# A change to a kernel

A Trainium2 kernel in raw Bass. Each change is traced through the code before it is run; then its result is given, and at the end why.

## The inputs

From the reference program:

~~~python
D_MODEL = 1024
BATCH = 1
SEQ = 128
DEPTH = 1
DEC_BATCH = 1
DEC_SEQ = 512
PAST_LEN = 256
GRID_W = 64
CONV_WIDTH = 512
CONV_K = 3
NA_HEADS = 8
NA_HEAD_DIM = 64
NA_WIDTH = NA_HEADS * NA_HEAD_DIM
WIN_H = 8
WIN_W = 16
COL_BLOCK = 16
COL_BAND = 32
PEER_HEADS = 8
PEER_KEY_DIM = 256
N_KEYS = 128
N_EXPERTS = N_KEYS * N_KEYS
PEER_TOPK = 16
PEER_BLOCK = 128
LN_EPS = 1e-5
NEG_INF = -1e30
ALPHA = (2 * DEPTH) ** 0.25
BETA = (8 * DEPTH) ** -0.25
IN_COLS = 3 * CONV_WIDTH + 3 * NA_WIDTH + 2 * D_MODEL
IN_SPLITS = (CONV_WIDTH, 2 * CONV_WIDTH, 3 * CONV_WIDTH,
             3 * CONV_WIDTH + NA_WIDTH, 3 * CONV_WIDTH + 2 * NA_WIDTH,
             3 * CONV_WIDTH + 3 * NA_WIDTH, 3 * CONV_WIDTH + 3 * NA_WIDTH + D_MODEL)
kernel_name = "hybrid_flow_shortconv_natten_peer_step"
_drawn_inputs = setup_inputs
def setup_inputs(seed: int = 0) -> dict:
    key = jax.random.key(seed)
    ks = jax.random.split(key, 24)
    def nrm(k, shape, s):
        return jax.random.normal(k, shape, jnp.float32) * s
    cache_shape = (DEC_BATCH, DEPTH, PAST_LEN, NA_HEADS, NA_HEAD_DIM)
    return {
        'x_prompt': nrm(ks[0], (BATCH, SEQ, D_MODEL), 1.0),
        'x_sample': nrm(ks[1], (DEC_BATCH, DEC_SEQ, D_MODEL), 1.0),
        'cache_k': nrm(ks[2], cache_shape, 1.0),
        'cache_v': nrm(ks[3], cache_shape, 1.0),
        'c': nrm(ks[4], (DEC_BATCH, D_MODEL), 1.0),
        'c_ctx': nrm(ks[5], (D_MODEL,), 1.0),
        'w_ada': nrm(ks[6], (DEPTH, D_MODEL, 6 * D_MODEL), 0.5 * D_MODEL ** -0.5),
        'b_ada': nrm(ks[7], (DEPTH, 6 * D_MODEL), 0.02),
        'w_in': nrm(ks[8], (DEPTH, D_MODEL, IN_COLS), D_MODEL ** -0.5),
        'conv_w': nrm(ks[9], (DEPTH, CONV_K, CONV_WIDTH), CONV_K ** -0.5),
        'w_conv_out': nrm(ks[10], (DEPTH, CONV_WIDTH, D_MODEL), CONV_WIDTH ** -0.5),
        'w_na_out': nrm(ks[11], (DEPTH, NA_WIDTH, D_MODEL), NA_WIDTH ** -0.5),
        'rpb': nrm(ks[12], (DEPTH, NA_HEADS, 2 * WIN_H - 1, 2 * WIN_W - 1), 0.1),
        'w_o': nrm(ks[13], (DEPTH, D_MODEL, D_MODEL), BETA * D_MODEL ** -0.5),
        'ln1_g': 1.0 + nrm(ks[14], (DEPTH, D_MODEL), 0.02),
        'ln1_b': nrm(ks[15], (DEPTH, D_MODEL), 0.02),
        'w_query': nrm(ks[16], (DEPTH, D_MODEL, PEER_HEADS * PEER_KEY_DIM), D_MODEL ** -0.5),
        'sub_keys': nrm(ks[17], (DEPTH, PEER_HEADS, 2, N_KEYS, PEER_KEY_DIM // 2), (PEER_KEY_DIM // 2) ** -0.5),
        'expert_u': nrm(ks[18], (DEPTH, N_EXPERTS, D_MODEL), D_MODEL ** -0.5),
        'expert_v': nrm(ks[19], (DEPTH, N_EXPERTS, D_MODEL), BETA),
        'ln2_g': 1.0 + nrm(ks[20], (DEPTH, D_MODEL), 0.02),
        'ln2_b': nrm(ks[21], (DEPTH, D_MODEL), 0.02),
    }
def setup_inputs(seed=0):
    import zlib
    import numpy as np
    out = dict(_drawn_inputs(seed))
    spreads = {}
    factors = {'cache_k': 7.762, 'cache_v': 6.773, 'rpb': 64.0, 'ln2_g': 8.702, 'ln2_b': 8.108}
    for name, (base, spread) in spreads.items():
        noise = np.random.default_rng([zlib.crc32(name.encode()), seed]).standard_normal(out[name].shape)
        drawn = base * np.exp(spread * noise) if base else spread * noise
        out[name] = __import__('jax').numpy.asarray(drawn.astype(out[name].dtype))
    for name, factor in factors.items():
        out[name] = (out[name] * factor).astype(out[name].dtype)
    return out
~~~

## The kernel

This version passes the check below. Parts that the changes do not touch are left out, as marked.

~~~python
from contextlib import ExitStack
import numpy as np
import concourse.bass as bass
from concourse import mybir
ALU = mybir.AluOpType
ACT = mybir.ActivationFunctionType
AX = mybir.AxisListType.X
F32 = mybir.dt.float32
U32 = mybir.dt.uint32
P = 128
D = 1024
KD = D // P
CTX, LAT = 128, 512
NT = CTX + LAT
TILES = NT // P
SECTIONS = ((0, CTX), (CTX, LAT))
GRID_W, ROWS = 64, 8
PAST = 256
HEADS, HD = 8, 64
WIN_W, COL_BLOCK, COL_BAND = 16, 16, 32
WIDE = COL_BLOCK + COL_BAND
BLOCKS = GRID_W // COL_BLOCK
RPB_H, RPB_W = 15, 31
PEER_HEADS, TOPK, NKEYS = 8, 16, 128
HK = PEER_HEADS * TOPK
CAND = TOPK * TOPK
GROUP = 8
GROUPS = HK // GROUP
SCALE = HD ** -0.5
ALPHA = 2.0 ** 0.25
EPS = 1e-5
NEG = -1e30
LOWEST = -3.0e38
HALF = 512
MERGE = ("gconv", "gna", "branch")
WSLOTS = 3
SUMMED_LATE = (3, 4)
QUAD = P // 4
LAG = 2
BAND_START = [min(max(j * COL_BLOCK - WIN_W // 2, 0), GRID_W - COL_BAND) for j in range(BLOCKS)]
MASK_OF = [0, 1, 1, 2]
def window_mask():
    m = np.zeros((P, 3, COL_BAND), np.float32)
    for j in (0, 1, 3):
        for p in range(P):
            q = j * COL_BLOCK + p % COL_BLOCK
            start = min(max(q - WIN_W // 2, 0), GRID_W - WIN_W)
            cols = BAND_START[j] + np.arange(COL_BAND)
            m[p, MASK_OF[j], (cols < start) | (cols >= start + WIN_W)] = NEG
    return m.reshape(P, 3 * COL_BAND)
def weight_loads():
    loads = [("ada", g) for g in range(4)]
    for n, g in enumerate(PROJ):
        loads.append(("in", g))
        if n < 4:
            loads += [("ada", 4 + 2 * n), ("ada", 5 + 2 * n)]
    loads.append(("in", 5))
    for s in range(2):
        for hf in range(2):
            loads += [("gconv", s, hf), ("gna", s, hf), ("branch", s, hf)]
        loads += [("out", s, 0), ("out", s, 1)]
        loads += [("query", s, g) for g in range(4)]
    return loads
PROJ = (0, 2, 1, 3, 4)
def mod_adds(g):
    return g + 1 if g < 4 else g + 2
def units():
    out = [("ctx", b, 0, 0) for b in range(2)]
    out += [("lat", hp, j, par) for hp in range(HEADS // 2) for j in range(BLOCKS) for par in range(2)]
    return out
UNITS = units()
NU = len(UNITS)
def exps_upto(n):
    return 4 * (n + 1) if n < 2 else 8 + (n - 1)
def outputs_upto(n):
    return n + 1 if n < 2 else 2 + (n - 1) // 2
def out_block(n):
    return n if n < 2 else 2 + (n - 2) // 2
def backbone(nc, x_prompt, x_sample, xT, ck_T, cache_v, c_T, w_ada, b_ada, w_in, convw_T, w_conv_out,
             w_na_out, rpb_rows, w_o, ln1_g, ln1_b, w_query, sub_keys_T, expert_u, expert_v, ln2_g, ln2_b,
             ident_in, mask_in, iota_in, pickrow_in,
             y_prompt, y_sample, new_k, new_v):
    mods_d = nc.dram_tensor("mods_d", (2, 6 * D), F32, kind="Internal").ap()
    x1_d = nc.dram_tensor("x1_d", (NT, D), F32, kind="Internal").ap()
    u2_d = nc.dram_tensor("u2_d", (NT, D), F32, kind="Internal").ap()
    def rows(prompt, sample, e):
        return prompt[0] if e == 0 else sample[0, (e - 1) * P:e * P, :]
    with ExitStack() as ctx:
        def sem(name):
            return ctx.enter_context(nc.semaphore(name))
        arena = ctx.enter_context(nc.sbuf_tensor("arena", [P, 53184], F32))
        psum = ctx.enter_context(nc.psum_tensor("psum", [P, 8 * HALF], F32))
        def bank(b, n=1):
            return psum[:, b * HALF:(b + n) * HALF]
        def at(off, *shape):
            n = int(np.prod(shape))
            v = arena[:, off:off + n]
            if len(shape) == 2:
                v = v.rearrange("p (a b) -> p a b", b=shape[1])
            if len(shape) == 3:
                v = v.rearrange("p (a b c) -> p a b c", b=shape[1], c=shape[2])
            return v
        W = [at(4096 * i, KD, HALF) for i in range(WSLOTS)] + [at(31744, KD, HALF)]
        UR = [at(12288 + 1024 * i, D) for i in range(GROUP)]
        UT = at(20480, KD, NT)
        Aq, Bk, Cy = at(25600, 4, NT), at(28160, 4, NT), at(30720, 4, NT)
        YNA = [at(33280, 4, CTX), at(33792, 4, LAT)]
        CT = at(33280, 4, NT)
        VB = at(35840, 2 * BLOCKS, HALF)
        MODS = at(35840, 6 * D)[0:2, :]
        CK = at(39936, 4, PAST)
        CV = at(40960, 2, HALF)
        WB = at(41984, HEADS, ROWS, WIDE)
        SK = at(45056, 2 * PEER_HEADS, NKEYS)
        V = at(17408, TILES, HALF)
        KTOK = at(19968, HALF)
        S = [[at(12288 + HALF * i, HALF) for i in range(2)], [at(8192 + HALF * i, HALF) for i in range(3)]]
        PT = [[at(13312 + HALF * i, HALF) for i in range(2)], [at(10240 + HALF * i, HALF) for i in range(2)]]
        PRM = [[at(12288 + 1024 * i, D) for i in range(5)],
               [at(35840 + 1024 * i, D) for i in range(5)]]
        XB = [at(17408, D), at(43008, D)]
        SG = [at(35328, 2, CTX), at(44032, 2, LAT)]
        MT = [at(33792, KD, CTX), at(25600, KD, LAT)]
        QT = [[at(o + 4 * P * i, 4, P) for i in range(2)] for o in (34816, 25600)]
        XR = [at(18432, D)] + [at(40960 + 1024 * (e % 2), D) for e in range(1, TILES)]
        U2 = [at(19456, D)] + [at(29696 + 1024 * (e % 2), D) for e in range(1, TILES)]
        CANDS = [at(12288 if e == 0 else 29696, PEER_HEADS, CAND) for e in range(TILES)]
        EQ = [at(14336 if e == 0 else 40960, PEER_HEADS, CAND) for e in range(TILES)]
        LATE = {e: at(35840 + 2048 * i, 4, HALF) for i, e in enumerate(SUMMED_LATE)}
        VR = [UR] + [[at(1024 * i, D) for i in range(GROUP)]] * (TILES - 1)
# ... lines 131 to 133 left out
        YR = [at(33792 + 1024 * i, D) for i in range(2)]
        small = [47104]
        def keep(*shape):
            v = at(small[0], *shape)
            small[0] += int(np.prod(shape))
            return v
        VAL = [keep(2 * PEER_HEADS * TOPK)] + [at(27648 + 256 * i, 2 * PEER_HEADS * TOPK) for i in range(TILES - 1)]
        IDXS = [keep(2 * PEER_HEADS * TOPK).bitcast(U32)] + [at(28672 + 256 * i, 2 * PEER_HEADS * TOPK).bitcast(U32)
                                                             for i in range(TILES - 1)]
        SW = keep(4, NKEYS)
        IDN, ZERO, PICKROW = keep(P), keep(HALF), keep(QUAD, QUAD)
        IDXF = keep(2 * PEER_HEADS * TOPK)
        EID, EIDF = [keep(HK).bitcast(U32) for _ in range(2)], [keep(HK) for _ in range(2)]
        EIDT = [keep(P).bitcast(U32) for _ in range(2)]
        WT = [keep(P) for _ in range(2)]
        GATE, WTOK, DOTS = [keep(HK) for _ in range(2)], keep(HK), [keep(HK) for _ in range(2)]
        WCOL = [keep(4, QUAD), keep(4, QUAD)]
        DOT, NUM = keep(GROUP), [keep(GROUP).bitcast(U32) for _ in range(2)]
        MODT, CONVW, MASK, IOTA = keep(16, 2), keep(4, 3), keep(3, COL_BAND), keep(TOPK)
        CT2, SIL = keep(KD, 2), keep(KD, 2)
        NMAX, RSUM, RINV = keep(3, 4), keep(3, 4), keep(3, 4)
        STAT, MV, RSTD = keep(12), keep(2), keep(2)
        SMAX, TOPS, GSUM = keep(HK), keep(PEER_HEADS, TOPK), keep(PEER_HEADS)
        POS, PA, AF, BF = keep(HK).bitcast(U32), keep(HK).bitcast(U32), keep(HK), keep(HK)
        assert small[0] <= 53184, small[0]
        w_land = [sem(f"w_land{i}") for i in range(WSLOTS + 1)]
        part_land = [[sem(f"{kind}_land{c}") for c in range(4)] for kind in MERGE]
        consts_in, x_in, bias_in, ctx_in = sem("consts_in"), sem("x_in"), sem("bias_in"), sem("ctx_in")
        bada_in, keys_in = sem("bada_in"), sem("keys_in")
        silu_step, ada_done, mod_added, modt_done, modt_ready = (
            sem("silu_step"), sem("ada_done"), sem("mod_added"), sem("modt_done"), sem("modt_ready"))
        u_ready, mods_out = sem("u_ready"), sem("mods_out")
        proj_done, proj_out, conv_step = sem("proj_done"), sem("proj_out"), sem("conv_step")
# ... lines 167 to 190 left out
        loads = weight_loads()
        slot_of, before, last, counts, landed = {}, {}, {}, [0] * (WSLOTS + 1), {}
        for n, key in enumerate(loads):
# ... lines 194 to 201 left out
        def freed_by(key):
            kind = key[0]
            if kind == "ada":
                return ada_done, key[1] + 1
            if kind == "in":
                return proj_done, 4 * (PROJ.index(key[1]) + 1) if key[1] != 5 else 20 + TILES
            if kind in MERGE:
                return merge_done if kind == "branch" else gates_done, 8 * key[1] + 4 * key[2] + 4
            if kind == "out":
                return wo_done, 1 if key[1] == 0 else TILES
            return q_done, key[2] + 1
        def weights(pe, key):
            pe.wait_ge(w_land[slot_of[key]], landed[key])
            return W[slot_of[key]]
        def merge_weights(pe, kind, s, hf, c):
            if hf == 0:
                return weights(pe, (kind, s, 0))
            pe.wait_ge(part_land[MERGE.index(kind)][c], (32 if kind == "branch" else 16) * (s + 1))
            return W[slot_of[kind, s, 1]]
        def s_buf(n):
            return S[0][n] if n < 2 else S[1][n % 3]
        def pt_buf(n):
            return PT[0][n] if n < 2 else PT[1][n % 2]
        def w_cols(w, c0, n=HALF):
            return w[:, c0:c0 + n].rearrange("(k p) n -> p k n", p=P)
        def all_stored(eng):
            for i in range(2):
                eng.wait_ge(store_out[i], 32 * len(range(i, TILES, 2)))
# ... lines 230 to 232 left out
            def load_u2(e):
                if e >= 3:
                    sp.wait_ge(u_free, HK * (e - 1) + GROUP)
                sp.dma_start(U2B[e], u2_d[e * P:(e + 1) * P, :]).then_inc(u2_in[e % 2], 16)
# ... lines 237 to 276 left out
            def load_x1(e):
                if e >= 2:
                    sp.wait_ge(fin_step, FIN * (e - 1))
                sp.dma_start(X1B[e % 2], x1_d[e * P:(e + 1) * P, :]).then_inc(x1_in[e % 2], 16)
            def second_gate(s):
                sp.dma_start(PRM2[0], mods_d[s:s + 1, 5 * D:6 * D].partition_broadcast(P)).then_inc(prm2_in, 16)
            def store_y(e):
                sp.wait_ge(fin_step, FIN * (e + 1))
                sp.dma_start(rows(y_prompt, y_sample, e), YR[e % 2]).then_inc(y_out[e % 2], 16)
# ... lines 286 to 305 left out
            sp.wait_ge(cache_out, 32)
        @block.gpsimd
        def _(pool):
            pool.dma_start(CT2, c_T).then_inc(consts_in, 16)
            pool.dma_start(IDN, ident_in).then_inc(consts_in, 16)
            pool.dma_start(MODS, b_ada[0:1, :].partition_broadcast(2)).then_inc(bada_in, 16)
            for k in range(KD):
                pool.dma_start(UT[:, k, :], xT[k * P:(k + 1) * P, :]).then_inc(x_in, 16)
            pool.dma_start(CONVW, convw_T).then_inc(consts_in, 16)
            pool.dma_start(MASK, mask_in.rearrange("p (a b) -> p a b", b=COL_BAND)).then_inc(consts_in, 16)
            pool.dma_start(IOTA, iota_in).then_inc(consts_in, 16)
            pool.dma_start(SK, sub_keys_T).then_inc(keys_in, 16)
            pool.dma_start(PICKROW, pickrow_in.partition_broadcast(P)).then_inc(pick_in, 16)
            length = rpb_rows.shape[1]
            for r in range(ROWS):
                for h in range(HEADS):
                    src = bass.AP(rpb_rows.tensor, h * RPB_H * RPB_W + (ROWS - 1 - r) * RPB_W,
                                  [[length, COL_BLOCK], [RPB_W, ROWS], [1, WIDE]])
                    pool.dma_start(WB[r * COL_BLOCK:(r + 1) * COL_BLOCK, h], src).then_inc(bias_in, 16)
            pool.wait_ge(mod_added, 14)
            pool.dma_start(mods_d, MODS).then_inc(mods_out, 16)
            pool.wait_ge(mods_out, 16)
            for t in range(2):
                pool.dma_start(CV[:, t, :], cache_v[0, 0, t * P:(t + 1) * P].rearrange("t h d -> t (h d)")
                               ).then_inc(ctx_in, 16)
            for c in range(4):
                pool.dma_start(CK[:, c, :], ck_T[c * P:(c + 1) * P, :]).then_inc(ctx_in, 16)
            pool.wait_ge(proj_out, 20 + TILES)
            for j in range(BLOCKS):
                for i in range(ROWS):
                    p0 = (i % 2) * GRID_W + BAND_START[j]
# ... lines 337 to 340 left out
            pool.dma_start(new_k[0, 0].rearrange("t h d -> t (h d)"), KTOK).then_inc(cache_out, 16)
            def fetch(side, table, b0, source, slots):
                own = slice(b0, b0 + 4)
                pool.tensor_copy(NUM[side][:, own], source).then_inc(num_ready, 1)
                pool.wait_ge(num_ready, 1)
                pool.sem_clear(num_ready)
                for b in range(b0, b0 + 4):
                    land = (u_land, v_land)[side][b]
                    pool.indirect_dma_start(slots[b], None, table[0], bass.IndirectOffsetOnAxis(
                        ap=NUM[side][:, b:b + 1], axis=0)).then_inc(land, 16)
            def stretch(n, u=None, v=None):
                with pool.Fori(0, n) as g:
                    for b0 in (0, 4):
                        if u:
                            e, g0 = u
                            pool.wait_ge(u_free, GROUP * g + (HK * e + GROUP * g0 + b0 + 4))
                            fetch(0, expert_u, b0, EID[e % 2][:, bass.ds(GROUP * g + (GROUP * g0 + b0), 4)], UR)
                        if v:
# ... lines 359 to 366 left out
            def routed(e):
                pool.wait_ge(pick_step, PICKS * (e + 1))
# ... lines 369 to 390 left out
        def _(pe):
            def ada(g):
                w = weights(pe, ("ada", g))
                if g >= 2:
                    pe.wait_ge(mod_added, mod_adds(g - 2))
                for k in range(KD):
                    mm = pe.matmul(bank(6 + g % 2)[0:2, :], SIL[:, k, :], w[:, k, :], start=k == 0, stop=k == KD - 1)
                mm.then_inc(ada_done, 1)
            def project(n):
                w = weights(pe, ("in", PROJ[n]))
                for c in range(4):
                    i = 4 * n + c
                    if i >= 2:
                        pe.wait_ge(proj_out, i - 1)
                    for k in range(KD):
                        for hf in range(2):
                            mm = pe.matmul(bank(2 * (i % 2) + hf)[:, 0:NT // 2], w[:, k, c * P:(c + 1) * P],
                                           UT[:, k, hf * (NT // 2):(hf + 1) * (NT // 2)],
                                           start=k == 0, stop=k == KD - 1)
                    mm.then_inc(proj_done, 1)
            pe.wait_ge(silu_step, 2)
            for g in range(4):
                ada(g)
            pe.wait_ge(mod_added, 5)
            pe.wait_ge(consts_in, 80)
            for m in range(16):
                mm = pe.transpose(bank(5)[:, 2 * m:2 * m + 2], MODS[:, m * P:(m + 1) * P], IDN[0:2, 0:2])
            mm.then_inc(modt_done, 1)
            pe.wait_ge(u_ready, 16)
            for n in range(5):
                project(n)
                if n < 4:
                    ada(4 + 2 * n)
                    ada(5 + 2 * n)
            w = weights(pe, ("in", 5))
            for t in range(TILES):
                pe.wait_ge(proj_out, 20 + t - 1)
                for k in range(KD):
                    mm = pe.matmul(bank(2 * (t % 2)), UT[:, k, t * P:(t + 1) * P], w[:, k, :], start=k == 0,
                                   stop=k == KD - 1)
                mm.then_inc(proj_done, 1)
            for c in range(4):
                mm = pe.transpose(bank(4)[:, c * P:(c + 1) * P], Bk[:, c, 0:CTX], IDN)
            mm.then_inc(kt_done, 1)
            def scores(n):
                kind, a, j, par = UNITS[n]
                out = bank(n % 2)
                if n == 0:
                    pe.wait_ge(proj_out, 20 + TILES)
                if n >= 2:
                    pe.wait_ge(s_scaled, n - 1)
                if n >= 4:
# ... lines 443 to 457 left out
            def turn(n):
                pe.wait_ge(norm_done, exps_upto(n))
                if n >= 2:
                    pe.wait_ge(pt_out, n - 1)
                for i in range(4):
                    mm = pe.transpose(bank(2 + n % 2)[:, i * P:(i + 1) * P], s_buf(n)[:, i * P:(i + 1) * P], IDN)
                mm.then_inc(pt_done, 1)
# ... lines 465 to 488 left out
            def attention(lo, hi):
                for n in range(lo, hi + 3):
                    if n < hi:
                        scores(n)
                    if lo + 2 <= n < hi + 2:
                        turn(n - 2)
                    if n >= lo + 3:
                        mix(n - 3)
                pe.wait_ge(po_out, outputs_upto(hi - 1))
            def rank_banks(e):
                return (4, 5) if e == 0 else (2, 3)
            def sum_banks(e):
                return bank(6 - 2 * (e % 2), 2)
            def rank_numbers(e):
                pe.wait_ge(pick_step, PICKS * (e + 1))
                if e >= 1:
                    pe.wait_ge(rank_out, 2 * e)
                pe.transpose(bank(rank_banks(e)[0])[:, 0:P], EIDF[e % 2], IDN).then_inc(rank_done, 1)
            def rank_weights(e):
                pe.wait_ge(weighed, e + 1)
                pe.transpose(bank(rank_banks(e)[1])[:, 0:P], WTOK, IDN).then_inc(rank_done, 1)
            def open_sums(e):
                y = sum_banks(e)
                if e >= 2:
                    pe.wait_ge(fin_step, FIN * (e - 2) + 1)
                for hf in range(2):
                    mm = pe.matmul(y[:, hf * HALF:(hf + 1) * HALF], ZERO[:, 0:P], ZERO, start=True, stop=False)
                if e == 0:
                    mm.then_inc(v_free, GROUP)
# ... lines 518 to 530 left out
            def close_sums(e):
                y = sum_banks(e)
                for hf in range(2):
                    mm = pe.matmul(y[:, hf * HALF:(hf + 1) * HALF], ZERO[:, 0:P], ZERO, start=False, stop=True)
                mm.then_inc(y_done, 1)
# ... lines 536 to 539 left out
                def context_sums(n):
                    sum_groups(0, summed[0], summed[0] + n)
                    summed[0] += n
# ... lines 543 to 571 left out
                def turn_u2(e):
                    pe.wait_ge(ln_step, LNS * (e + 1))
                    if e >= 1:
                        pe.wait_ge(ut_out, e)
                    for k in range(KD):
                        mm = pe.transpose(bank(4, 2)[:, k * P:(k + 1) * P],
                                          U2[e][:, k * P:(k + 1) * P], IDN)
                    mm.then_inc(ut_done, 1)
# ... lines 580 to 596 left out
                def key_scores(i):
                    pe.wait_ge(q_out, i + 1)
                    if i >= 2:
                        if (i - 2) // 4 in SUMMED_LATE:
                            pe.wait_ge(ss_out, i - 1 - 4 * SUMMED_LATE[0])
                        else:
                            pe.wait_ge(topk_step, 20 * (i - 1))
                    for c in range(4):
                        mm = pe.matmul(bank(2 + i % 2)[:, c * P:(c + 1) * P], QT[s][i % 2][:, c, :],
                                       SK[:, 4 * (i % 4) + c, :], start=True, stop=True)
                    mm.then_inc(ss_done, 1)
# ... lines 608 to 641 left out
                close_sums(e)
        @block.scalar
        def _(act):
            act.wait_ge(consts_in, 80)
            act.activation(SIL, CT2, ACT.Sigmoid).then_inc(silu_step, 1)
            for i in range(20 + TILES):
                act.wait_ge(proj_done, i + 1)
                b0 = 2 * (i % 2)
                if i < 20:
                    n, c = divmod(i, 4)
                    if i == 12:
                        act.wait_ge(conv_step, 22)
                    dst = (Aq, Bk, Cy, Aq, Bk)[n][:, c, :].rearrange("p (a b) -> p a b", a=2)
                    src = bank(b0, 2).rearrange("p (a b) -> p a b", a=2)[:, :, 0:NT // 2]
                else:
                    b0 = 2 * ((i - 20) % 2)
                    dst, src = V[:, i - 20, :], bank(b0)
                if i // 4 == 3:
                    act.activation(dst[:, 0, 0:CTX], src[:, 0, 0:CTX], ACT.Copy)
                    lat = Aq[:, i % 4, CTX:NT].rearrange("p (j r c) -> p r j c", j=BLOCKS, r=ROWS)
                    early = (NT // 2 - CTX) // GRID_W
                    act.activation(lat[:, 0:early], src[:, 0, CTX:].rearrange("p (r j c) -> p r j c", j=BLOCKS, c=COL_BLOCK),
                                   ACT.Copy)
                    dst = lat[:, early:ROWS]
                    src = src[:, 1, :].rearrange("p (r j c) -> p r j c", j=BLOCKS, c=COL_BLOCK)
                act.activation(dst, src, ACT.Copy).then_inc(proj_out, 1)
            act.wait_ge(kt_done, 1)
            act.activation(KTOK, bank(4), ACT.Copy).then_inc(kt_out, 1)
            def scale(n):
                act.wait_ge(sc_done, n + 1)
                if n >= 3:
                    act.wait_ge(pt_done, n - 2)
                if UNITS[n][0] == "ctx":
                    dst, src = s_buf(n), bank(n % 2)
                else:
                    dst, src = s_buf(n)[:, PAST:HALF], bank(6 + n % 2)[:, 0:PAST]
                act.activation(dst, src, ACT.Copy, scale=SCALE).then_inc(s_scaled, 1)
            def exponents(n):
                act.wait_ge(max_done, n + 1)
                parts = 4 if UNITS[n][0] == "ctx" else 1
                for i in range(parts):
                    v = s_buf(n)[:, i * (HALF // parts):(i + 1) * (HALF // parts)]
                    act.activation(v, v, ACT.Exp, bias=NMAX[:, n % 3, i:i + 1], accum_out=RSUM[:, n % 3, i:i + 1]
                                   ).then_inc(exp_done, 1)
            def take_turned(n):
                act.wait_ge(pt_done, n + 1)
                if n >= 2:
                    act.wait_ge(pv_done, n - 1)
                act.activation(pt_buf(n), bank(2 + n % 2), ACT.Copy).then_inc(pt_out, 1)
            def take_out(n):
                kind, a, j, par = UNITS[n]
# ... lines 693 to 704 left out
            def gate_exponents(e):
                act.wait_ge(pick_step, PICKS * e + SUB_AT)
                act.activation(SMAX, SMAX, ACT.Exp).then_inc(gexp_done, 1)
            def attention(lo, hi):
                for n in range(lo, hi + 3):
                    if n < hi:
                        scale(n)
                    if lo < n <= hi:
                        exponents(n - 1)
                    if lo + 2 <= n <= hi + 1:
                        take_turned(n - 2)
                    if n >= lo + 3:
                        take_out(n - 3)
                    if n == 9:
                        gate_exponents(0)
            def weigh(e):
                act.wait_ge(dots_out, GROUPS * (e + 1))
                if e >= 1:
                    act.wait_ge(rank_done, 2 * e)
                act.activation(WTOK, DOTS[e % 2], ACT.Gelu).then_inc(gelu_done, 1)
            def take_rank(e, n):
                dst, b = ((EIDT, WT)[n][e % 2], (4 if e == 0 else 2) + n)
                act.wait_ge(rank_done, 2 * e + n + 1)
                if e >= 2:
                    act.wait_ge(v_free, HK * (e - 1) + GROUP)
                act.activation(dst.rearrange("p (i j) -> p j i", j=4),
                               bank(b)[:, 0:P].rearrange("p (j i) -> p j i", j=4), ACT.Copy).then_inc(rank_out, 1)
            def load_x(e):
                act.dma_start(XB[min(e, 1)], rows(x_prompt, x_sample, e)).then_inc(xb_in, 16)
# ... lines 734 to 770 left out
                def keep_scores(i):
                    if i // 4 in SUMMED_LATE:
                        act.wait_ge(ss_done, i + 1)
                        act.activation(LATE[i // 4][:, i % 4, :], bank(2 + i % 2), ACT.Copy).then_inc(ss_out, 1)
# ... lines 775 to 784 left out
            def deviation(e):
                act.wait_ge(fin_step, FIN * e + 6)
                act.activation(RSTD[:, 0:1], MV[:, 1:2], ACT.Sqrt).then_inc(fsqrt_done, 1)
# ... lines 788 to 803 left out
        def _(dve):
            def layer_norm(step, base, out, gain, shift, sqrt_sem, sqrt_count):
# ... lines 806 to 809 left out
                dve.wait_ge(step, base + 3)
                dve.tensor_scalar(MV[:, 1:2], MV[:, 1:2], EPS, None, ALU.add).then_inc(step, 1)
                dve.wait_ge(sqrt_sem, sqrt_count)
                dve.reciprocal(RSTD[:, 1:2], RSTD[:, 0:1]).then_inc(step, 1)
                dve.wait_ge(step, base + 5)
                dve.tensor_scalar(out, out, MV[:, 0:1], RSTD[:, 1:2], ALU.subtract, ALU.mult).then_inc(step, 1)
                dve.wait_ge(step, base + 6)
                dve.tensor_tensor(out, out, gain, ALU.mult).then_inc(step, 1)
                dve.wait_ge(step, base + 7)
                dve.tensor_tensor(out, out, shift, ALU.add).then_inc(step, 1)
            dve.memset(ZERO, 0.0).then_inc(zero_set, 1)
            dve.wait_ge(silu_step, 1)
            dve.tensor_tensor(SIL, SIL, CT2, ALU.mult).then_inc(silu_step, 1)
            dve.wait_ge(bada_in, 16)
            def add_mods(g):
                dve.wait_ge(ada_done, g + 1)
                own = MODS[:, g * HALF:(g + 1) * HALF]
                dve.tensor_tensor(own, own, bank(6 + g % 2)[0:2, :], ALU.add).then_inc(mod_added, 1)
            for g in range(4):
                add_mods(g)
            dve.wait_ge(mod_added, 4)
            dve.tensor_scalar(MODS[:, D:2 * D], MODS[:, D:2 * D], 1.0, None, ALU.add).then_inc(mod_added, 1)
            dve.wait_ge(modt_done, 1)
            dve.tensor_copy(MODT, bank(5)[:, 0:32].rearrange("p (a b) -> p a b", b=2)).then_inc(modt_ready, 1)
            dve.wait_ge(modt_ready, 1)
            dve.wait_ge(x_in, 16 * KD)
            for k in range(KD):
                for s, (t0, n_tok) in enumerate(SECTIONS):
                    v = UT[:, k, t0:t0 + n_tok]
                    dve.tensor_scalar(v, v, MODT[:, KD + k, s:s + 1], MODT[:, k, s:s + 1], ALU.mult, ALU.add
                                      ).then_inc(u_ready, 1)
            for g in range(4, 10):
                add_mods(g)
            dve.wait_ge(proj_out, 12)
            dve.wait_ge(consts_in, 80)
            dve.tensor_tensor(Aq, Aq, Bk, ALU.mult).then_inc(conv_step, 1)
            dve.wait_ge(conv_step, 1)
            for c in range(4):
                dve.tensor_scalar(CT[:, c, :], Aq[:, c, :], CONVW[:, c, 1:2], None, ALU.mult).then_inc(conv_step, 1)
            dve.wait_ge(conv_step, 5)
            for c in range(4):
# ... lines 851 to 859 left out
                                             ).then_inc(conv_step, 1)
            dve.wait_ge(conv_step, 21)
            dve.tensor_tensor(Cy, Cy, CT, ALU.mult).then_inc(conv_step, 1)
            for g in range(10, 12):
                add_mods(g)
            dve.wait_ge(mod_added, 13)
            dve.tensor_scalar(MODS[:, 4 * D:5 * D], MODS[:, 4 * D:5 * D], 1.0, None, ALU.add).then_inc(mod_added, 1)
            def window(n):
                kind, a, j, par = UNITS[n]
                if kind == "lat":
                    if n == 2:
                        dve.wait_ge(bias_in, 16 * ROWS * HEADS)
                    dve.wait_ge(sc_done, n + 1)
                    if n >= 3:
# ... lines 874 to 877 left out
                    dve.scalar_tensor_tensor(v, bank(n % 2)[:, 0:PAST].rearrange("p (r c) -> p r c", c=COL_BAND), SCALE,
                                             WB[:, h, :, off:off + COL_BAND], ALU.mult, ALU.add).then_inc(win_step, 1)
                    dve.wait_ge(win_step, 2 * (n - 2) + 1)
                    mask = MASK[:, MASK_OF[j]:MASK_OF[j] + 1, :].to_broadcast([P, ROWS, COL_BAND])
                    dve.tensor_tensor(v, v, mask, ALU.add).then_inc(win_step, 1)
                    dve.wait_ge(win_step, 2 * (n - 1))
                dve.wait_ge(s_scaled, n + 1)
                parts = 4 if kind == "ctx" else 1
                dve.tensor_reduce(NMAX[:, n % 3, 0:parts], s_buf(n).rearrange("p (a b) -> p a b", a=parts), AX, ALU.max,
                                  negate=True).then_inc(max_done, 1)
            def normalise(n):
                parts = 4 if UNITS[n][0] == "ctx" else 1
                dve.wait_ge(exp_done, exps_upto(n))
                dve.reciprocal(RINV[:, n % 3, 0:parts], RSUM[:, n % 3, 0:parts]).then_inc(recip_done, 1)
                dve.wait_ge(recip_done, n + 1)
                for i in range(parts):
                    v = s_buf(n)[:, i * (HALF // parts):(i + 1) * (HALF // parts)]
                    dve.tensor_scalar(v, v, RINV[:, n % 3, i:i + 1], None, ALU.mult).then_inc(norm_done, 1)
            def dot_products(e, g, b0, n):
                for b in range(b0, b0 + n):
                    dve.wait_ge(u_land[b], 16 * GROUPS * e + 16 * g + 16)
                    dve.tensor_tensor_reduce(UR[b], UR[b], U2B[e], 1.0, 0.0, ALU.mult, ALU.add,
                                             DOT[:, b:b + 1]).then_inc(u_free, 1)
            def keep_dots(e, g):
                dve.wait_ge(u_free, GROUP * g + (HK * e + 2 * GROUP))
                dve.tensor_copy(DOTS[e % 2][:, bass.ds(GROUP * g, GROUP)], DOT).then_inc(dots_out, 1)
                dve.wait_ge(dots_out, GROUPS * e + g + 1)
# ... lines 905 to 929 left out
                def done(ins):
                    step[0] += 1
                    ins.then_inc(pick_step, 1)
                def settle():
                    dve.wait_ge(pick_step, step[0])
# ... lines 935 to 940 left out
                def best(lo):
                    for h in range(PEER_HEADS):
                        done(dve.max(TOPS[:, h, lo:lo + 8], CANDS[e][:, h, :]))
                def places(lo):
                    for h in range(PEER_HEADS):
                        done(dve.max_index(pos[:, h, lo:lo + 8], TOPS[:, h, lo:lo + 8], CANDS[e][:, h, :]))
                def key_numbers(side):
                    digit = digits[side].rearrange("p (h k) -> p h k", k=TOPK)
                    done(dve.tensor_tensor(eq, digit.unsqueeze(3).to_broadcast(cube), iota, ALU.is_equal))
                    settle()
                    done(dve.tensor_tensor(eq, eq, idxf[:, :, side, :].unsqueeze(2).to_broadcast(cube), ALU.mult))
                    settle()
                    done(dve.tensor_reduce(digit, eq, AX, ALU.add))
# ... lines 954 to 1036 left out
                def best(c, lo):
                    o = (4 * qg + c) * TOPK + lo
                    return slice(o, o + 8)
# ... lines 1040 to 1065 left out
            def groups(e, lo, hi):
                if lo == hi:
                    return
                with dve.Fori(lo, hi) as g:
                    dot_products(e, g, 0, GROUP)
                    keep_dots(e, g)
            def weigh(e):
                dve.wait_ge(gelu_done, e + 1)
                dve.tensor_tensor(WTOK, WTOK, GATE[e % 2], ALU.mult).then_inc(weighed, 1)
            def choose(e):
                for qg in range(4):
                    rank_keys(e, qg)
                for part in range(PARTS):
                    route(e, part)
# ... lines 1080 to 1111 left out
FINISHED_IN = {1: (), 2: (0,), 3: (1,), 4: (2,), 5: (3, 4)}
LNS = 12
FIN = 10
SUB_AT = 2 + 5 * PEER_HEADS + 1
ROUTE_AT = (0, 2 + PEER_HEADS, 2 + 3 * PEER_HEADS, SUB_AT, SUB_AT + 7, SUB_AT + 10, SUB_AT + 15)
PARTS = len(ROUTE_AT) - 1
PICKS = ROUTE_AT[-1]
CTX_GROUPS = (5, 7, 9, 11, 13, 15, 16, 16, 16)
LAT_DOTS = 14
_OUTS = [((1, CTX, D), "y_prompt"), ((1, LAT, D), "y_sample"), ((1, 1, CTX, HEADS, HD), "new_k"),
         ((1, 1, CTX, HEADS, HD), "new_v")]
def kernel(**inputs):
# ... lines 1124 to 1130 left out
    laid = {
# ... lines 1132 to 1138 left out
        "w_o": i["w_o"], "ln1_g": i["ln1_g"], "ln1_b": i["ln1_b"], "w_query": i["w_query"],
        "sub_keys_T": i["sub_keys"][0].reshape(2 * PEER_HEADS, NKEYS, P).transpose(2, 0, 1),
        "expert_u": i["expert_u"], "expert_v": i["expert_v"], "ln2_g": i["ln2_g"], "ln2_b": i["ln2_b"],
        "ident_in": _np.eye(P, dtype=_np.float32), "mask_in": window_mask(),
        "iota_in": _np.tile(_np.arange(TOPK, dtype=_np.float32), (P, 1)),
        "pickrow_in": _np.eye(QUAD, dtype=_np.float32).reshape(1, QUAD, QUAD),
    }
    nc = _bacc.Bacc("TRN2", target_bir_lowering=False, num_devices=1)
    arrays, args = {}, []
    for name, a in laid.items():
        a = _np.ascontiguousarray(a)
        arrays[f"in_{name}_dram"] = a
        args.append(nc.dram_tensor(f"in_{name}_dram", a.shape, _mybir.dt.from_np(a.dtype), kind="ExternalInput").ap())
    for shape, name in _OUTS:
        args.append(nc.dram_tensor(f"out_{name}_dram", shape, F32, kind="ExternalOutput").ap())
# ... lines 1154 to 1157 left out
~~~

## The check

Each version is built for the chip and then run in the instruction-level simulator with its race detector on. The run must end, and the outputs must be finite and agree with the reference within bounds. A version can fail by a data race, a semaphore race, a deadlock, NaN or inf, wrong values, a read of memory that it has not written, or a refusal by the build. The simulator fills memory that was never written with NaN and refuses most reads of bytes that still belong to an earlier tile. The race detector takes semaphore waits and drains, with what follows from them, as order. Queue order serves between TensorE's matmuls and transposes, except in the row-tile case below; on another engine it does not order a compute instruction's write after an earlier compute instruction's read, whatever the distance. It also counts as data races, when nothing orders them, two engines on one PSUM bank and 32-partition quadrant, reads included; two matmuls from different row tiles of one tiling mode into one bank and quadrant; and two Pool instructions in which different Q7 cores both read or both write the same 16 partitions, the cores being counted from each operand's start partition. A wait on an engine's compute instruction covers its earlier compute instructions. Most reads of SBUF or PSUM bytes last written under another tensor's name are refused, padding included.

## Change 1, to the kernel above

~~~diff
--- before.py
+++ after.py
@@ -54,14 +54,15 @@
         loads.append(("in", g))
         if n < 4:
             loads += [("ada", 4 + 2 * n), ("ada", 5 + 2 * n)]
-    loads.append(("in", 5))
     for s in range(2):
         for hf in range(2):
             loads += [("gconv", s, hf), ("gna", s, hf), ("branch", s, hf)]
         loads += [("out", s, 0), ("out", s, 1)]
         loads += [("query", s, g) for g in range(4)]
     return loads
-PROJ = (0, 2, 1, 3, 4)
+PROJ = (0, 2, 1, 5, 3, 4)
+PROJ_AT = (0, 4, 8, 12, 12 + TILES, 16 + TILES, 20 + TILES)
+PROJ_ALL = PROJ_AT[-1]
 def mod_adds(g):
     return g + 1 if g < 4 else g + 2
 def units():
@@ -78,7 +79,7 @@
     return n if n < 2 else 2 + (n - 2) // 2
 def backbone(nc, x_prompt, x_sample, xT, ck_T, cache_v, c_T, w_ada, b_ada, w_in, convw_T, w_conv_out,
              w_na_out, rpb_rows, w_o, ln1_g, ln1_b, w_query, sub_keys_T, expert_u, expert_v, ln2_g, ln2_b,
-             ident_in, mask_in, iota_in, pickrow_in,
+             ident_in, sel_in, mask_in, iota_in, pickrow_in,
              y_prompt, y_sample, new_k, new_v):
     mods_d = nc.dram_tensor("mods_d", (2, 6 * D), F32, kind="Internal").ap()
     x1_d = nc.dram_tensor("x1_d", (NT, D), F32, kind="Internal").ap()
@@ -108,6 +109,8 @@
         CT = at(33280, 4, NT)
         VB = at(35840, 2 * BLOCKS, HALF)
         MODS = at(35840, 6 * D)[0:2, :]
+        SILP = at(12288, KD, QUAD)
+        PARTS4 = [at(12544 + HALF * i, HALF) for i in range(2)]
         CK = at(39936, 4, PAST)
         CV = at(40960, 2, HALF)
         WB = at(41984, HEADS, ROWS, WIDE)
@@ -150,7 +153,7 @@
         WCOL = [keep(4, QUAD), keep(4, QUAD)]
         DOT, NUM = keep(GROUP), [keep(GROUP).bitcast(U32) for _ in range(2)]
         MODT, CONVW, MASK, IOTA = keep(16, 2), keep(4, 3), keep(3, COL_BAND), keep(TOPK)
-        CT2, SIL = keep(KD, 2), keep(KD, 2)
+        CT2, SIL, SEL = keep(KD, 2), keep(KD, 2), keep(2)
         NMAX, RSUM, RINV = keep(3, 4), keep(3, 4), keep(3, 4)
         STAT, MV, RSTD = keep(12), keep(2), keep(2)
         SMAX, TOPS, GSUM = keep(HK), keep(PEER_HEADS, TOPK), keep(PEER_HEADS)
@@ -160,6 +163,7 @@
         part_land = [[sem(f"{kind}_land{c}") for c in range(4)] for kind in MERGE]
         consts_in, x_in, bias_in, ctx_in = sem("consts_in"), sem("x_in"), sem("bias_in"), sem("ctx_in")
         bada_in, keys_in = sem("bada_in"), sem("keys_in")
+        cond_in, ada_out, ada_summed = sem("cond_in"), sem("ada_out"), sem("ada_summed")
         silu_step, ada_done, mod_added, modt_done, modt_ready = (
             sem("silu_step"), sem("ada_done"), sem("mod_added"), sem("modt_done"), sem("modt_ready"))
         u_ready, mods_out = sem("u_ready"), sem("mods_out")
@@ -204,7 +208,7 @@
             if kind == "ada":
                 return ada_done, key[1] + 1
             if kind == "in":
-                return proj_done, 4 * (PROJ.index(key[1]) + 1) if key[1] != 5 else 20 + TILES
+                return proj_done, PROJ_AT[PROJ.index(key[1]) + 1]
             if kind in MERGE:
                 return merge_done if kind == "branch" else gates_done, 8 * key[1] + 4 * key[2] + 4
             if kind == "out":
@@ -306,8 +310,6 @@
             sp.wait_ge(cache_out, 32)
         @block.gpsimd
         def _(pool):
-            pool.dma_start(CT2, c_T).then_inc(consts_in, 16)
-            pool.dma_start(IDN, ident_in).then_inc(consts_in, 16)
             pool.dma_start(MODS, b_ada[0:1, :].partition_broadcast(2)).then_inc(bada_in, 16)
             for k in range(KD):
                 pool.dma_start(UT[:, k, :], xT[k * P:(k + 1) * P, :]).then_inc(x_in, 16)
@@ -330,7 +332,7 @@
                                ).then_inc(ctx_in, 16)
             for c in range(4):
                 pool.dma_start(CK[:, c, :], ck_T[c * P:(c + 1) * P, :]).then_inc(ctx_in, 16)
-            pool.wait_ge(proj_out, 20 + TILES)
+            pool.wait_ge(proj_out, PROJ_AT[4])
             for j in range(BLOCKS):
                 for i in range(ROWS):
                     p0 = (i % 2) * GRID_W + BAND_START[j]
@@ -392,43 +394,63 @@
             def ada(g):
                 w = weights(pe, ("ada", g))
                 if g >= 2:
+                    pe.wait_ge(ada_out, g - 1)
+                for k in range(KD):
+                    j = k % 4
+                    mm = pe.matmul(bank(6 + g % 2)[QUAD * j:QUAD * (j + 1), :], SILP[:, k, :], w[:, k, :],
+                                   start=k < 4, stop=k >= 4, tile_position=(0, QUAD * j))
+                mm.then_inc(ada_done, 1)
+            def ada_sum(g):
+                pe.wait_ge(ada_out, g + 1)
+                if g >= 2:
                     pe.wait_ge(mod_added, mod_adds(g - 2))
-                for k in range(KD):
-                    mm = pe.matmul(bank(6 + g % 2)[0:2, :], SIL[:, k, :], w[:, k, :], start=k == 0, stop=k == KD - 1)
-                mm.then_inc(ada_done, 1)
+                pe.matmul(bank(4 + g % 2)[0:2, :], SEL, PARTS4[g % 2], start=True, stop=True).then_inc(ada_summed, 1)
             def project(n):
                 w = weights(pe, ("in", PROJ[n]))
                 for c in range(4):
-                    i = 4 * n + c
+                    i = PROJ_AT[n] + c
                     if i >= 2:
                         pe.wait_ge(proj_out, i - 1)
                     for k in range(KD):
+                        if i == 0:
+                            pe.wait_ge(u_ready, 2 * (k + 1))
                         for hf in range(2):
                             mm = pe.matmul(bank(2 * (i % 2) + hf)[:, 0:NT // 2], w[:, k, c * P:(c + 1) * P],
                                            UT[:, k, hf * (NT // 2):(hf + 1) * (NT // 2)],
                                            start=k == 0, stop=k == KD - 1)
                     mm.then_inc(proj_done, 1)
-            pe.wait_ge(silu_step, 2)
-            for g in range(4):
+            def project_values():
+                w = weights(pe, ("in", 5))
+                for t in range(TILES):
+                    i = PROJ_AT[3] + t
+                    pe.wait_ge(proj_out, i - 1)
+                    for k in range(KD):
+                        mm = pe.matmul(bank(2 * (i % 2)), UT[:, k, t * P:(t + 1) * P], w[:, k, :], start=k == 0,
+                                       stop=k == KD - 1)
+                    mm.then_inc(proj_done, 1)
+            pe.wait_ge(silu_step, 3)
+            pe.wait_ge(cond_in, 48)
+            ada(0)
+            for g in range(1, 4):
                 ada(g)
+                ada_sum(g - 1)
+            ada_sum(3)
             pe.wait_ge(mod_added, 5)
-            pe.wait_ge(consts_in, 80)
             for m in range(16):
                 mm = pe.transpose(bank(5)[:, 2 * m:2 * m + 2], MODS[:, m * P:(m + 1) * P], IDN[0:2, 0:2])
             mm.then_inc(modt_done, 1)
-            pe.wait_ge(u_ready, 16)
-            for n in range(5):
-                project(n)
+            for n in range(6):
+                if PROJ[n] == 5:
+                    project_values()
+                else:
+                    project(n)
+                if 1 <= n <= 4:
+                    ada_sum(2 + 2 * n)
+                    ada_sum(3 + 2 * n)
                 if n < 4:
                     ada(4 + 2 * n)
                     ada(5 + 2 * n)
-            w = weights(pe, ("in", 5))
-            for t in range(TILES):
-                pe.wait_ge(proj_out, 20 + t - 1)
-                for k in range(KD):
-                    mm = pe.matmul(bank(2 * (t % 2)), UT[:, k, t * P:(t + 1) * P], w[:, k, :], start=k == 0,
-                                   stop=k == KD - 1)
-                mm.then_inc(proj_done, 1)
+            pe.wait_ge(proj_out, PROJ_ALL)
             for c in range(4):
                 mm = pe.transpose(bank(4)[:, c * P:(c + 1) * P], Bk[:, c, 0:CTX], IDN)
             mm.then_inc(kt_done, 1)
@@ -436,7 +458,7 @@
                 kind, a, j, par = UNITS[n]
                 out = bank(n % 2)
                 if n == 0:
-                    pe.wait_ge(proj_out, 20 + TILES)
+                    pe.wait_ge(proj_out, PROJ_ALL)
                 if n >= 2:
                     pe.wait_ge(s_scaled, n - 1)
                 if n >= 4:
@@ -642,28 +664,40 @@
                 close_sums(e)
         @block.scalar
         def _(act):
-            act.wait_ge(consts_in, 80)
+            for dst, src in ((CT2, c_T), (SEL, sel_in), (IDN, ident_in)):
+                act.dma_start(dst, src).then_inc(cond_in, 16)
+            act.wait_ge(cond_in, 48)
             act.activation(SIL, CT2, ACT.Sigmoid).then_inc(silu_step, 1)
-            for i in range(20 + TILES):
+            def take_partial(g):
+                act.wait_ge(ada_done, g + 1)
+                if g >= 2:
+                    act.wait_ge(ada_summed, g - 1)
+                act.activation(PARTS4[g % 2], bank(6 + g % 2), ACT.Copy).then_inc(ada_out, 1)
+            for g in range(4):
+                take_partial(g)
+            for i in range(PROJ_ALL):
+                if i in PROJ_AT[1:5]:
+                    g = 2 + 2 * PROJ_AT.index(i)
+                    take_partial(g)
+                    take_partial(g + 1)
                 act.wait_ge(proj_done, i + 1)
                 b0 = 2 * (i % 2)
-                if i < 20:
-                    n, c = divmod(i, 4)
-                    if i == 12:
+                if PROJ_AT[3] <= i < PROJ_AT[4]:
+                    dst, src = V[:, i - PROJ_AT[3], :], bank(b0)
+                else:
+                    n, c = divmod(i if i < PROJ_AT[3] else i - TILES, 4)
+                    if i == PROJ_AT[4]:
                         act.wait_ge(conv_step, 22)
                     dst = (Aq, Bk, Cy, Aq, Bk)[n][:, c, :].rearrange("p (a b) -> p a b", a=2)
                     src = bank(b0, 2).rearrange("p (a b) -> p a b", a=2)[:, :, 0:NT // 2]
-                else:
-                    b0 = 2 * ((i - 20) % 2)
-                    dst, src = V[:, i - 20, :], bank(b0)
-                if i // 4 == 3:
-                    act.activation(dst[:, 0, 0:CTX], src[:, 0, 0:CTX], ACT.Copy)
-                    lat = Aq[:, i % 4, CTX:NT].rearrange("p (j r c) -> p r j c", j=BLOCKS, r=ROWS)
-                    early = (NT // 2 - CTX) // GRID_W
-                    act.activation(lat[:, 0:early], src[:, 0, CTX:].rearrange("p (r j c) -> p r j c", j=BLOCKS, c=COL_BLOCK),
-                                   ACT.Copy)
-                    dst = lat[:, early:ROWS]
-                    src = src[:, 1, :].rearrange("p (r j c) -> p r j c", j=BLOCKS, c=COL_BLOCK)
+                    if n == 3:
+                        act.activation(dst[:, 0, 0:CTX], src[:, 0, 0:CTX], ACT.Copy)
+                        lat = Aq[:, c, CTX:NT].rearrange("p (j r c) -> p r j c", j=BLOCKS, r=ROWS)
+                        early = (NT // 2 - CTX) // GRID_W
+                        act.activation(lat[:, 0:early],
+                                       src[:, 0, CTX:].rearrange("p (r j c) -> p r j c", j=BLOCKS, c=COL_BLOCK), ACT.Copy)
+                        dst = lat[:, early:ROWS]
+                        src = src[:, 1, :].rearrange("p (r j c) -> p r j c", j=BLOCKS, c=COL_BLOCK)
                 act.activation(dst, src, ACT.Copy).then_inc(proj_out, 1)
             act.wait_ge(kt_done, 1)
             act.activation(KTOK, bank(4), ACT.Copy).then_inc(kt_out, 1)
@@ -818,13 +852,14 @@
                 dve.wait_ge(step, base + 7)
                 dve.tensor_tensor(out, out, shift, ALU.add).then_inc(step, 1)
             dve.memset(ZERO, 0.0).then_inc(zero_set, 1)
-            dve.wait_ge(silu_step, 1)
-            dve.tensor_tensor(SIL, SIL, CT2, ALU.mult).then_inc(silu_step, 1)
+            dve.memset(SILP, 0.0).then_inc(silu_step, 1)
+            dve.wait_ge(silu_step, 2)
+            dve.tensor_tensor(SILP[:, :, 0:2], SIL, CT2, ALU.mult).then_inc(silu_step, 1)
             dve.wait_ge(bada_in, 16)
             def add_mods(g):
-                dve.wait_ge(ada_done, g + 1)
+                dve.wait_ge(ada_summed, g + 1)
                 own = MODS[:, g * HALF:(g + 1) * HALF]
-                dve.tensor_tensor(own, own, bank(6 + g % 2)[0:2, :], ALU.add).then_inc(mod_added, 1)
+                dve.tensor_tensor(own, own, bank(4 + g % 2)[0:2, :], ALU.add).then_inc(mod_added, 1)
             for g in range(4):
                 add_mods(g)
             dve.wait_ge(mod_added, 4)
@@ -838,10 +873,10 @@
                     v = UT[:, k, t0:t0 + n_tok]
                     dve.tensor_scalar(v, v, MODT[:, KD + k, s:s + 1], MODT[:, k, s:s + 1], ALU.mult, ALU.add
                                       ).then_inc(u_ready, 1)
-            for g in range(4, 10):
+            for g in range(4, 8):
                 add_mods(g)
             dve.wait_ge(proj_out, 12)
-            dve.wait_ge(consts_in, 80)
+            dve.wait_ge(consts_in, 48)
             dve.tensor_tensor(Aq, Aq, Bk, ALU.mult).then_inc(conv_step, 1)
             dve.wait_ge(conv_step, 1)
             for c in range(4):
@@ -860,7 +895,7 @@
                                              ).then_inc(conv_step, 1)
             dve.wait_ge(conv_step, 21)
             dve.tensor_tensor(Cy, Cy, CT, ALU.mult).then_inc(conv_step, 1)
-            for g in range(10, 12):
+            for g in range(8, 12):
                 add_mods(g)
             dve.wait_ge(mod_added, 13)
             dve.tensor_scalar(MODS[:, 4 * D:5 * D], MODS[:, 4 * D:5 * D], 1.0, None, ALU.add).then_inc(mod_added, 1)
@@ -1139,7 +1174,8 @@
         "w_o": i["w_o"], "ln1_g": i["ln1_g"], "ln1_b": i["ln1_b"], "w_query": i["w_query"],
         "sub_keys_T": i["sub_keys"][0].reshape(2 * PEER_HEADS, NKEYS, P).transpose(2, 0, 1),
         "expert_u": i["expert_u"], "expert_v": i["expert_v"], "ln2_g": i["ln2_g"], "ln2_b": i["ln2_b"],
-        "ident_in": _np.eye(P, dtype=_np.float32), "mask_in": window_mask(),
+        "ident_in": _np.eye(P, dtype=_np.float32),
+        "sel_in": _np.tile(_np.eye(QUAD, 2, dtype=_np.float32), (4, 1)), "mask_in": window_mask(),
         "iota_in": _np.tile(_np.arange(TOPK, dtype=_np.float32), (P, 1)),
         "pickrow_in": _np.eye(QUAD, dtype=_np.float32).reshape(1, QUAD, QUAD),
     }
~~~

### Trace

1. The diff, hunk by hunk.
 - `weight_loads`/`PROJ`: group 5 (values) moves to fourth place; `PROJ_AT` = (0,4,8,12,17,21,25), `PROJ_ALL` = 25.
 - Arguments: `sel_in`. Buffers: `SILP` 12288..12544, `PARTS4` 12544..13568, `SEL` (2 words in `keep`).
 - Semaphores: `cond_in`, `ada_out`, `ada_summed`. `freed_by` uses `PROJ_AT`.
 - Pool: two constant loads leave; the wait before VB becomes `proj_out` 17.
 - PE: `ada` writes four column tiles in banks 6/7; `ada_sum` folds them into bank 4/5; `project_values` is new; `u_ready` is waited per k; `kt` transposes follow `proj_out` 25.
 - ACT: loads CT2, SEL, IDN; `take_partial` copies banks 6/7 to `PARTS4`; V is taken at i = 12..16.
 - DVE: memset and product of `SILP`; `add_mods` reads banks 4/5; adds 4..7 precede the convolution, 8..11 follow it.
 - Host: `sel_in` array.

2. Space. The `keep` sizes add to 5906 words with `SEL`, so 47104 + 5906 = 53010, under the asserted 53184. The arena itself does not grow.

3. First writers. `SILP` gets a DVE memset (one increment of `silu_step`), and ACT's Sigmoid gives another. DVE waits for 2, which needs both, then writes columns 0:2 and makes it 3. PE waits for 3 and for `cond_in` 48, so CT2, SEL and IDN have landed in full. `consts_in` now counts CONVW, MASK and IOTA, which is 48, and the DVE wait says 48. All bytes have writers.

4. Is the tiled `ada` legal and right? Each matmul has K=128 and M=32, with output at partition 32j and `tile_position=(0, 32j)`. Row tile 0 is common to all. k<4 starts each quadrant once; k≥4 accumulates in the same quadrant. The Trainium skill's PSUM page has a starting matmul clear only the quadrants it writes, so the groups do not disturb one another. SEL is 1 at rows 32j+m, column m, so the second matmul adds four partials for rows 0 and 1. The arithmetic holds.

5. Do the early trips run? PE: ada 0, 1, sum 0, ada 2, sum 1, ada 3, sum 2, sum 3. `take_partial(2)` needs `ada_summed` 1, given by sum 0. sum 2 needs `ada_out` 3 and `mod_added` 1; sum 3 needs 4 and 2. All are produced without PE having to pass the waiting point. `mod_added` 5 follows and the MODS transposes run.

6. Middle trips. n=1: `project(1)` i=6 waits `proj_out` 5, so ACT must first pass `take_partial(4)`, `(5)`; ada 4, 5 were issued at n=0 and sums 2, 3 are done. n=2: ACT takes 6, 7 before i=8, needing `ada_summed` 5 and 6 from n=1. n=3: it takes 8, 9 before i=12, needing `ada_summed` 7 and 8 from n=2. n=4: it takes 10, 11 before i=17, needing `ada_summed` 9 and 10 from n=3. No cycle appears.

7. The convolution. ACT stops at i=17 for `conv_step` 22. DVE needs `ada_summed` 8 (sums 6, 7 at n=2) and `proj_out` 12, both before i=17. sum 8 and sum 9 need `mod_added` 8 and 9, from adds 6 and 7 done before the convolution. sum 10 needs 10, which is add 8 after it, and PE reaches sum 10 only after `project(4)`. No deadlock here.

8. Projection banks. Values use bank 2*(i%2) on both sides: 0, 2, 0, 2, 0 for i=12..16. i=17 gives `divmod(12, 4)` = (3, 0), the query destination, and i=21 gives (4, 0), the keys. Every i≥2 waits `proj_out` i-1, covering the read two back. The order matches `weight_loads`. The slot-assignment lines are left out.

9. V and pool. `proj_out` 17 covers V's five copies. MODS, which VB overlaps, was stored behind `mods_out` 16 earlier in pool's order. `SILP` and `PARTS4` overlap S[0] and PT[0]; `scale(0)` waits `sc_done` 1, which comes on PE after all ada matmuls and sums.

10. Bank 5 reuse. The MODS transposes write bank 5 after `mod_added` 5, so add 3 has read it. DVE copies MODT out of bank 5; sum 5 next writes that bank, after `project(0)` waited on `u_ready`, which DVE raises after that copy. This closes.

11. Bank 4 reuse at the other end. sum 10 writes `bank(4 + g % 2)` = bank 4, partitions 0:2. `add_mods(10)` on DVE reads it after `ada_summed` 11 and raises `mod_added` to 12. The next writer of bank 4 is `pe.transpose(bank(4)[:, c * P:(c + 1) * P], Bk[:, c, 0:CTX], IDN)`, c=0 to 3, over all 128 partitions and 512 columns. Which wait puts it after add 10?

12. PE's waits after sum 10, in turn:
 - sum 11: `ada_out` 12 (ACT) and `mod_added` `mod_adds(9)` = 11. Adds 0..9 plus the one scalar step make 11, so add 10 is not included.
 - `project(5)`: `w_land` for ("in", 4), whose slot release goes by `freed_by`, on `ada_done` or `proj_done`, both PE's own counts; then `proj_out` 20 to 23.
 - `pe.wait_ge(proj_out, PROJ_ALL)`: raised by ACT, whose last tie to DVE is `conv_step` 22 at i=17, raised before add 8.
 None reaches `mod_added` 12.

13. Could another path close it? ACT from i=17 to 24 waits only on `proj_done`. DVE must wait for sum 11 before add 11, but that orders DVE after PE, not PE after DVE. PE's queue order does not bind DVE's read. In the version before, the adds read banks 6 and 7, so the bank 4 transposes had no add to wait for. Sixteen matmuls for each of four columns probably leave DVE time, but that is timing, not order.

14. So the transposes (PE write) and add 10 (DVE read) touch bank 4, quadrant 0, unordered. The skill's PSUM page says two engines on one bank and quadrant must be kept apart by a semaphore. Bank 5's add 11 has its next writer among later, partly unprinted lines; the printed `turn` waits on DVE's `norm_done` before going on.

15. Forecast. Counts, addresses, values and progress hold in the traced places. The one fault is the missing order between `add_mods(10)` and the `kt` transposes on bank 4, present on every schedule as an order gap. A data race, on PSUM, is the expected first failure.

Verdict before the run: it fails with a data race (chance of passing: 10 in 100).

### Result

The version failed with a data race.

~~~text
PsumBankConflict: PSUM bank conflict (core 0): PE WRITE(psum) and the earlier DVE READ(psum) both use PSUM bank 4, partitions 0-31, and nothing orders them: the earlier instruction is DVE instruction #54 and engine PE is only synchronized with DVE instructions through #53.
Prior Instruction I-5578 : DVE TensorTensor wait:S[ada_summed]>=11 out=[dt.float32@arena_set+40960:[[53184, 2], [1, 512]]] in=[dt.float32@arena_set+40960:[[53184, 2], [1, 512]], dt.float32@psum_set+2048:[[4096, 2], [1, 512]]] op=AluOpType.add  update:S[mod_added]++1
Current Instruction I-2176 :  PE Matmult wait:S[proj_out]>=25 out=[dt.float32@psum_set+2048:[[4096, 128], [1, 128]]] in=[dt.float32@arena_set+48128:[[53184, 128], [1, 128]], dt.float32@arena_set+28160:[[53184, 128], [1, 128]]] start_tensor_calc=True stop_tensor_calc=True is_transpose=True tile_size=(128, 128) tile_position=(0, 0) 
~~~

## Trying a fix

Step 14 found this fault. DVE instruction #54 is add 10, which waits `ada_summed` 11 and reads bank 4; PE's transpose of `Bk`, waiting only `proj_out` 25, writes it, and PE is synchronized with DVE only through #53. `mod_added` reaches 12 at add 10 and 13 at add 11, the bank 5 reader.

~~~diff
--- before.py
+++ after.py
@@ -452,4 +452,5 @@
                     ada(5 + 2 * n)
             pe.wait_ge(proj_out, PROJ_ALL)
+            pe.wait_ge(mod_added, mod_adds(11))
             for c in range(4):
                 mm = pe.transpose(bank(4)[:, c * P:(c + 1) * P], Bk[:, c, 0:CTX], IDN)
~~~

`mod_adds(11)` is 13, raised when adds 10 and 11 have finished, so banks 4 and 5 are both released before the transposes. Add 11 needs only sum 11, which PE issues earlier, and the convolution needs nothing later, so no cycle arises. The uncounted increment to 14 follows DVE's own wait for 13. Left-out slot assignment and loads are the main remaining risk, since a race there could have been hidden. Chance of passing: 88 in 100.

The patched version passed the check.

The pass confirms that the wait before the `Bk` transposes cures the race in the check's model; the patched version was not run on a chip. Waiting for 13 rather than 12 also orders the transposes after add 11, which bank 4 does not need, so their overlap with that add is given up. A wait for `mod_adds(10)` there would also order the bank 4 transposes after add 10; it was not run, and the order of bank 5's next writer after add 11 would then rest partly on left-out lines. The forecast's worry about slot assignment rested on left-out lines.

## Why change 1 failed

The rule is the check's, and the Trainium skill's PSUM page agrees: two engines on one bank and 32-partition quadrant must be kept apart by a semaphore. Before the change the adds read banks 6 and 7, so bank 4 had no add to wait for. On a chip, overlap raises `PSUM_COLLISION` and gives wrong read data; transposes landing first would give the add wrong numbers. How often that timing occurs was not measured.

The trace in hindsight. Steps 11 to 13 decided it: they name the bank, the add and the transposes, and show that PE's last wait on `mod_added` leaves the add out.

One sentence of step 13 is too narrow. ACT does not wait only on `proj_done` from i=17 on: at i=17 it also waits on `ada_done` and `ada_summed` in `take_partial`, and on `conv_step` 22, as steps 6 and 12 have it. None of these waits covers add 10, so the conclusion stands.

Step 13's remark on timing was a guess, marked as such and not used. Step 8 leaves the slot lines open, and step 14 leaves bank 5's next writer partly to unprinted lines. In the patched version the wait for 13 covers add 11 too. Its pass bears out, for the check, the progress and arithmetic argued in steps 4 to 10.

To carry over. When a change moves a PSUM result to another bank, find that bank's next writer after the last trip and count whether its waits include the last reader on the other engine; a wait written for reuse two trips back does not by itself cover the final reads.
